# A change to a kernel

A Trainium2 kernel in raw Bass. Each change is traced through the code before it is run; then its result is given, and at the end why.

## The inputs

From the reference program:

~~~python
D_MODEL = 1024
BATCH = 1
SEQ = 1024
DEPTH = 1
DEC_BATCH = 8
DEC_SEQ = 1
PAST_LEN = 4096
PAGE_SIZE = 128
HEAD_DIM = 64
D_ATTN = D_MODEL // 2
N_HEADS = D_ATTN // HEAD_DIM
D_CONV = D_MODEL - D_ATTN
CONV_WIDTH = 3
WIN_KEYS = 128
DILATIONS = (1, 4, 16)
MAX_WINDOW = WIN_KEYS * max(DILATIONS)
N_GROUPS = 4
EXPERTS_PER_GROUP = 8
N_EXPERTS = N_GROUPS * EXPERTS_PER_GROUP
TOP_K = 2
D_EXPERT = D_MODEL // 2
MOE_BLOCK = 128
EPS = 1e-6
NEG = -1e30
kernel_name = 'hymba_dilated_shortconv_hmoe_step'
_drawn_inputs = setup_inputs
def setup_inputs(seed: int = 0) -> dict:
    key = jax.random.key(seed)
    ks = jax.random.split(key, 20)
    w_buf = min(MAX_WINDOW, PAST_LEN)
    def nrm(k, shape, scale):
        return jax.random.normal(k, shape, jnp.float32) * scale
    def gain(k, shape):
        return 1.0 + 0.01 * jax.random.normal(k, shape, jnp.float32)
    return {
        'x_prompt': nrm(ks[0], (BATCH, SEQ, D_MODEL), 1.0),
        'x_sample': nrm(ks[1], (DEC_BATCH, DEC_SEQ, D_MODEL), 1.0),
        'cache_k': nrm(ks[2], (DEPTH, DEC_BATCH, w_buf, N_HEADS, HEAD_DIM), 1.0),
        'cache_v': nrm(ks[3], (DEPTH, DEC_BATCH, w_buf, N_HEADS, HEAD_DIM), 1.0),
        'state_conv': nrm(ks[4], (DEPTH, DEC_BATCH, CONV_WIDTH - 1, D_CONV), 1.0),
        'norm_mix': gain(ks[5], (DEPTH, D_MODEL)),
        'w_in': nrm(ks[6], (DEPTH, D_MODEL, 3 * D_ATTN + 3 * D_CONV), D_MODEL ** -0.5),
        'conv_w': nrm(ks[7], (DEPTH, CONV_WIDTH, D_CONV), CONV_WIDTH ** -0.5),
        'norm_out_attn': gain(ks[8], (DEPTH, D_ATTN)),
        'norm_out_conv': gain(ks[9], (DEPTH, D_CONV)),
        'w_out': nrm(ks[10], (DEPTH, D_MODEL, D_MODEL), D_MODEL ** -0.5),
        'norm_ffn': gain(ks[11], (DEPTH, D_MODEL)),
        'w_router_group': nrm(ks[12], (DEPTH, D_MODEL, N_GROUPS), D_MODEL ** -0.5),
        'b_router_group': nrm(ks[13], (DEPTH, N_GROUPS), 0.01),
        'w_router_expert': nrm(ks[14], (DEPTH, D_MODEL, N_EXPERTS), D_MODEL ** -0.5),
        'b_router_expert': nrm(ks[15], (DEPTH, N_EXPERTS), 0.01),
        'w_gate': nrm(ks[16], (DEPTH, N_EXPERTS, D_MODEL, D_EXPERT), D_MODEL ** -0.5),
        'w_up': nrm(ks[17], (DEPTH, N_EXPERTS, D_MODEL, D_EXPERT), D_MODEL ** -0.5),
        'w_down': nrm(ks[18], (DEPTH, N_EXPERTS, D_EXPERT, D_MODEL), D_EXPERT ** -0.5),
        'norm_final': gain(ks[19], (D_MODEL,)),
    }
def setup_inputs(seed=0):
    import zlib
    import numpy as np
    out = dict(_drawn_inputs(seed))
    spreads = {}
    factors = {'norm_mix': 2.959,
     'norm_out_attn': 4.3,
     'norm_out_conv': 4.614,
     'norm_ffn': 3.223,
     'b_router_group': 8.0,
     'b_router_expert': 4.92,
     'norm_final': 5.648}
    for name, (base, spread) in spreads.items():
        noise = np.random.default_rng([zlib.crc32(name.encode()), seed]).standard_normal(out[name].shape)
        drawn = base * np.exp(spread * noise) if base else spread * noise
        out[name] = __import__('jax').numpy.asarray(drawn.astype(out[name].dtype))
    for name, factor in factors.items():
        out[name] = (out[name] * factor).astype(out[name].dtype)
    return out
~~~

## The kernel

This version passes the check below. Parts that the changes do not touch are left out, as marked.

~~~python
from contextlib import ExitStack
import numpy as np
import concourse.bass as bass
from concourse import mybir
F32 = mybir.dt.float32
F32R = mybir.dt.float32r
I32 = mybir.dt.int32
ALU = mybir.AluOpType
ACT = mybir.ActivationFunctionType
X = mybir.AxisListType.X
P = 128
D = 1024
KD = D // P
SEQ = 1024
NS = 8
NTOK = SEQ + NS
NT = SEQ // P + 1
NQ = SEQ // P
# ... lines 19 to 27 left out
CLS = P // STRIDE
# ... lines 29 to 31 left out
NE = 32
NGRP = 4
# ... lines 34 to 36 left out
HEAD = 64
TAIL = SLOTS - HEAD
QUART = 256
FIRST = NGRP
LAST = NGRP
EARLY = 4
MID = NE - FIRST
LIGHT = 9 + LAST
HEAVY = MID - LIGHT
MORE = -(-(NTOK + TAIL) // SLOTS) - 1
OVER = (2 * NTOK + LIGHT * TAIL) // SLOTS + 1
NCOL = FIRST + OVER
# ... lines 49 to 56 left out
def rows(t):
    return P if t < NQ else NS
KNOWN = NTOK - 2 * P
def token_row(t):
    return P * (t - 2) if t >= 2 else KNOWN + P * t
# ... lines 62 to 87 left out
def program(nc, a):
    with ExitStack() as ctx:
        def sb(name, shape, dt=F32):
            return ctx.enter_context(nc.sbuf_tensor(name, shape, dt))
        def sem(name):
            return ctx.enter_context(nc.semaphore(name))
        base = -(-nc.sbuf_base // 32) * 32
        def at(name, offset, shape, dt=F32):
            return nc.alloc_sbuf_tensor_at(name, [P] + list(shape), dt, offset=base + offset)[:]
# ... lines 97 to 104 left out
        XRES, WEI, TMP, END = 10112, 47104, 194560, 212832
        TENTH = 210784
# ... lines 107 to 117 left out
        gates = keep("gates", [2, NT])
        gidx = keep("gidx", [NCOL], I32)
        sidx = keep("sidx", [NCOL], I32)
# ... lines 121 to 126 left out
        ident, ramp = cst[:, 0:P], cst[:, P:2 * P]
        before, ones = cst[:, 2 * P:3 * P], cst[:, 3 * P:4 * P]
# ... lines 129 to 131 left out
        half_of, quarter_of = (cst[:, 4 * P + 2 * NT + i:4 * P + 2 * NT + i + 1] for i in (1, 2))
# ... lines 133 to 188 left out
        xres = at("xres", XRES, [NT, D])
# ... lines 190 to 242 left out
        def unit(i):
            return WEI + 16384 * i
        RING = (0, 6, 7, 2, 4, 1, 3, 5, None, 8)
        ring = [at(f"expert_w{i}", TENTH if u is None else unit(u), [2 * HALF]) for i, u in enumerate(RING)]
        def by_rows(w):
            return w.rearrange("p (k n) -> p k n", k=KD)
# ... lines 249 to 257 stand in the diff
        sidx_t = pack("sidx_tail", [NCOL], I32)
        gmid = pack("gidx_mid", [MID], I32)
        smid = pack("sidx_mid", [MID], I32)
        smid_t = pack("sidx_mid_tail", [MID], I32)
        emid = pack("expert_mid", [MID], I32)
        r_key = pack("r_load", [MID])
# ... lines 264 to 279 left out
        xg = pack("x_rows", [D])
        xg_first = at("x_rows_first", MISC, [D])
        xT = pack("xT", [KD, SLOTS])
        y_head = pack("y_halves", [D // 2])
        y_tail = pack("y_quarters", [QUART])
# ... lines 285 to 305 stand in the diff
        y_halves = y_d.rearrange("r (h c) -> (r h) c", h=2)
        y_quarters = y_d.rearrange("r (q c) -> (r q) c", q=4)
# ... lines 308 to 387 left out
        class Flow:
            def __init__(self, tag):
                self.rows_in = sem(f"{tag}_rows_in")
                self.sent = sem(f"{tag}_sent")
# ... lines 392 to 394 left out
                self.head_done = sem(f"{tag}_head_done")
# ... lines 396 to 399 left out
                self.tail_hid = sem(f"{tag}_tail_hid")
# ... lines 401 to 403 left out
                self.y_done = sem(f"{tag}_y_done")
                self.tail_out = sem(f"{tag}_tail_out")
                self.y_out = sem(f"{tag}_y_out")
                self.staged = sem(f"{tag}_staged")
                self.held = sem(f"{tag}_held")
        first = Flow("expert")
        landed = [sem(f"weights_in{i}") for i in range(len(RING))]
        more_in = sem("more_in")
        sorted_in = sem("experts_sorted")
# ... lines 413 to 424 stand in the diff
        fin_out = sem("fin_out")
        out_sent = [sem(f"out_sent{s}") for s in range(NO)]
# ... lines 427 to 470 left out
        def unload_queries(scale, i, n, ps):
            cols = columns_of("q", n)
# ... lines 473 to 543 left out
        rank_at = list(range(HEAVY, HEAVY + EARLY))
# ... lines 545 to 550 left out
        TAILS = tails[NE]
# ... lines 552 to 577 left out
        def _(sp):
# ... lines 579 to 639 left out
            for emptied, last in ((act_emptied, taken["act"]), (dve_emptied, taken["dve"])):
                sp.wait_ge(emptied, last)
# ... lines 642 to 649 left out
            for k in range(KD):
# ... lines 651 to 653 left out
                    sp.wait_ge(o_ready, 4)
# ... lines 655 to 662 stand in the diff
            sp.dma_start(wr, a["w_router"]).then_inc(router_in, 16)
            sp.dma_start(gffn_k, a["gain_ffn"]).then_inc(router_in, 16)
            sp.dma_start(rbias, a["b_router"].partition_broadcast(P)).then_inc(router_in, 16)
            for t in turn[1:3] + turn[0:1] + turn[3:NT]:
# ... lines 667 to 670 left out
                src = a["x_prompt"][t * P:(t + 1) * P, :] if t < NQ else a["x_sample"]
                sp.dma_start(xres[0:rows(t), t, :], src).then_inc(xres_in[t], 16)
            def load_weights(i, of={}):
# ... lines 674 to 676 left out
                else:
                    if b not in of:
                        pick = rank_at[b - FIRST]
                        of[b] = sp.value_load(emid[0:1, pick:pick + 1], min_val=0, max_val=NE - 1)
                    where = bass.ds(of[b] * P, P)
                for h in range(2):
                    sp.dma_start(ring[i % len(RING)][:, h * HALF:(h + 1) * HALF],
                                 a[f"w_{kind}"][where, h * HALF:(h + 1) * HALF]).then_inc(landed[i % len(RING)], 16)
# ... lines 685 to 704 left out
            for i in range(len(RING), len(items)):
                kind, b = items[i - len(RING)]
                if kind == "down":
                    sp.wait_ge(first.y_done, b + 1)
                elif heavy[b]:
                    sp.wait_ge(first.tail_done, tails[b] + 1)
                else:
                    sp.wait_ge(first.head_done, b + 1)
                if items[i][1] == FIRST:
                    sp.wait_ge(sorted_in, 1)
# ... lines 715 to 734 stand in the diff
                    for kind, place in (("gate", 2), ("up", 3), ("down", 4)):
                        for h in range(2):
# ... lines 737 to 754 stand in the diff
            sp.wait_ge(kn_out, 16 * MA * 4)
        @block.tensor
        def _(pe):
            mm = nc.tensor.matmul
            pe.wait_ge(pool_step, 1)
            pe.wait_ge(norm_in, 16)
            for half in range(2):
                ins = mm(bank(4 + half), ones_row, gmix_row[:, half * 512:(half + 1) * 512], start=True, stop=True)
            ins.then_inc(gmix_spread, 1)
            pe.wait_ge(const_in, 16)
            def keep_clock(n, out, width):
                for _ in range(n):
                    mm(out[:, 0:width], ident, cst[:, 0:width], start=True, stop=True, skip_group_check=True)
            keep_clock(2, bank(6), 256)
            def proj(g):
# ... lines 770 to 789 left out
                else:
# ... lines 791 to 797 left out
                    cols = columns_of(kind, n)
# ... lines 799 to 931 left out
            def weigh_values(n):
# ... lines 933 to 952 left out
                for chunk in range(far_chunks(i)):
                    keys = far_keys(i, chunk)
                    probs = pt[n % 2][0:keys, 2 + chunk, :, :].rearrange("p (h e) q -> p h e q", h=2)
                    for c in range(STRIDE):
                        cols = slice(CLS * c, CLS * (c + 1))
# ... lines 958 to 1090 left out
            def turn_places():
# ... lines 1092 to 1095 left out
                ins.then_inc(placed_turned, 1)
# ... lines 1097 to 1133 left out
            def head_gate_up(f, n, gate, gate_in, up, up_in, uses, behind=None, warm=0):
# ... lines 1135 to 1149 left out
                ins.then_inc(f.head_done, 1)
            def tail_gate_up(f, m, gate, up):
                if not isinstance(m, int) or m > 0:
                    pe.wait_ge(f.tail_hid, m)
# ... lines 1154 to 1159 left out
            def turn_hidden(f, n, m):
# ... lines 1161 to 1163 left out
                pe.wait_ge(f.tail_hid, m + 1)
# ... lines 1165 to 1173 left out
            def tail_down(f, t, w, hT):
                if not isinstance(t, int) or t > 0:
                    pe.wait_ge(f.tail_out, 2 * t)
# ... lines 1177 to 1182 left out
            def down(f, n, t, w, w_in, uses, hT, between=None):
# ... lines 1184 to 1189 left out
                if not isinstance(n, int) or n > 0:
                    pe.wait_ge(f.y_out, 2 * n)
                for m in range(DE // P):
                    for half in range(2):
                        ins = mm(bank(2)[HEAD * half:HEAD * (half + 1), :], hT[:, m, 0:HEAD],
                                 w[:, m, half * 512:(half + 1) * 512], start=(m == 0), stop=(m == DE // P - 1),
                                 skip_group_check=True)
                ins.then_inc(f.y_done, 1)
# ... lines 1198 to 1212 left out
                turn_hidden(first, b, tails[b])
                turn_next_rows(b)
# ... lines 1215 to 1224 stand in the diff
                    down_of(b - 1, lambda: turn_next_rows(b))
                    if heavy[b]:
                        turn_hidden(first, b, tails[b])
                    else:
                        turn_hidden_head(first, b)
# ... lines 1230 to 1236 stand in the diff
                pe.wait_ge(first.y_out, 2 * NE)
                place_further()
                with pe.Fori(0, more, 1) as o:
                    n = pe.snap(o + NE)
                    loads = pe.snap(96 * o + 96)
                    t = pe.snap(o + TAILS)
# ... lines 1243 to 1245 left out
                    head_gate_up(first, n, gate, more_in, up, more_in, (loads, loads))
                    tail_gate_up(first, t, gate, up)
# ... lines 1248 to 1271 stand in the diff
            ps = group_psum(g)
            if kind == "k":
                return copy(kT[:, i, n * TC:(n + 1) * TC], ps[:, 0:TC])
            if kind == "rows":
                return copy(srow[:, i, :], ps[0:NS, :])
            if kind == "v":
                return copy(vT[i % 2][:, n * TC:(n + 1) * TC], ps[:, 0:TC])
            if kind == "vn":
                return copy(srow[:, 2, i * P:(i + 1) * P], ps[0:NS, 0:P])
        @block.scalar
        def _(act):
# ... lines 1283 to 1287 left out
            def square_sum(t):
# ... lines 1289 to 1291 left out
                nc.scalar.activation(std_x[0:w, t:t + 1], ssq_x[0:w, t:t + 1], ACT.Sqrt, bias=eps[0:w, :],
                                     scale=1.0 / D).then_inc(std_ready, 1)
            def upper_weights(t):
# ... lines 1295 to 1298 left out
                nc.scalar.copy(w_hi[t % 2], w_raw[t % 3]).then_inc(w_hi_ready, 1)
            def store_turned(turned, name, m, count, out):
                act.wait_ge(blocks_turned, count)
                for b in range(P // 32):
                    cols = slice(m * P + 32 * b, m * P + 32 * (b + 1))
# ... lines 1304 to 1312 left out
            for g, (kind, i, n) in enumerate(groups):
# ... lines 1314 to 1350 left out
                if tiles.index((kind, i)) == VALUES_AT + NS // 2 - 1:
                    act.wait_ge(spv_used, NS)
                    nc.scalar.copy(kv[:, 0, 0:NS * P], bank(4, 2)).then_inc(sample_copied, 1)
# ... lines 1354 to 1362 left out
            def copy_pT(n):
                if n >= 2:
                    act.wait_ge(pv_done, n - 1)
                for g in units_of(n, "act"):
                    keys, cols = unit_area(g)
                    act.wait_ge(pT_ready, g + 1)
                    nc.scalar.copy(pt[n % 2].rearrange("p s k q -> p s (k q)")[0:keys, units[g][1], 0:cols],
                                   unit_psum(g)[0:keys, 0:cols]).then_inc(pT_act, 1)
# ... lines 1371 to 1387 left out
            def hold_sample():
# ... lines 1389 to 1392 left out
                nc.scalar.copy(s_held[1], bank(SAMPLE_BANK)[:, P:512]).then_inc(sample_held, 1)
            def bring_sample():
# ... lines 1395 to 1397 left out
                nc.scalar.copy(bank(SAMPLE_BACK)[:, P:512], s_held[1]).then_inc(sample_held, 1)
            def roots_both():
                act.wait_ge(s_attn, 5)
                for p in range(2):
                    w = rows(turn[p])
                    cols = slice(2 * p, 2 * p + 2)
# ... lines 1404 to 1411 left out
            def squares(p, parts=(0, 1, 2, 3)):
# ... lines 1413 to 1423 left out
                cols = slice(t * P, t * P + w)
# ... lines 1425 to 1459 left out
            def root_ffn(p):
# ... lines 1461 to 1466 left out
                nc.scalar.activation(std_f[0:w, c:c + 1], ssq_f[0:w, c:c + 1], ACT.Sqrt, bias=eps[0:w, :],
                                     scale=1.0 / D).then_inc(std_f_ready, 1)
# ... lines 1469 to 1487 left out
            def copy_rows(f, n, slots=SLOTS):
                for half in range(2):
                    act.wait_ge(f.xT_ready, 2 * n + (half + 1))
                    turned = bank(4 + half).rearrange("p (k i r) -> p k r i", k=4, i=32)
                    nc.scalar.copy(xT[:, 4 * half:4 * half + 4, 0:slots].rearrange("p k (r i) -> p k r i", i=32),
                                   turned[:, :, 0:slots // 32, :]).then_inc(f.xT_done, 1)
            def silu_head(f, n):
                act.wait_ge(f.head_done, n + 1)
                if not isinstance(n, int) or n > 0:
                    act.wait_ge(f.head_hid, n)
                nc.scalar.activation(sg[0:HEAD, :], bank(0)[HEAD:P, :], ACT.Silu).then_inc(f.head_silu, 1)
            def silu_tail(f, t):
                act.wait_ge(f.tail_done, t + 1)
                if not isinstance(t, int) or t > 0:
                    act.wait_ge(f.tail_hid, t)
                nc.scalar.activation(sg[HEAD:P, 0:QUART], bank(1)[0:HEAD, 0:QUART], ACT.Silu).then_inc(f.tail_silu, 1)
# ... lines 1504 to 1512 stand in the diff
            nc.scalar.activation(r_g, r_g, ACT.Exp)
            nc.scalar.activation(r_v, r_v, ACT.Exp).then_inc(gexp_ready, 1)
            act.wait_ge(out_misc, 16 * 4)
            for b in range(NE):
# ... lines 1517 to 1523 stand in the diff
                    copy_tail_y(first, tails[b - 1])
                if b + 1 < NE:
                    copy_rows(first, b + 1, SLOTS if heavy[b + 1] else HEAD)
                if b >= 1:
# ... lines 1528 to 1541 stand in the diff
                    copy_rows(first, n)
                    silu_head(first, n)
# ... lines 1544 to 1565 stand in the diff
                    act.wait_ge(fin_out, i - 1)
                nc.scalar.activation(std_f[0:w, c:c + 1], ssq_f[0:w, c:c + 1], ACT.Sqrt, bias=eps[0:w, :],
                                     scale=1.0 / D).then_inc(fin_std, 1)
# ... lines 1569 to 1572 left out
        def _(dve):
# ... lines 1574 to 1603 left out
            def own_scores():
# ... lines 1605 to 1607 left out
                vec.tensor_tensor(sscore[0:NS, 3, :].rearrange("p (b h) -> p b h", b=NS),
                                  ssm.rearrange("p (b h) -> p b h", b=NS),
                                  own_sum.unsqueeze(1).broadcast_to([NS, NS, H]), ALU.add).then_inc(scored, 1)
            def conv(m):
# ... lines 1612 to 1621 left out
                vec.tensor_copy(uout[:, m, :], u[:, SEQ:NTOK + 2]).then_inc(u_ready, 1)
# ... lines 1623 to 1719 left out
            def copy_pT(n):
                if n >= 2:
                    dve.wait_ge(pv_done, n - 1)
                for g in units_of(n, "dve"):
                    keys, cols = unit_area(g)
                    dve.wait_ge(pT_ready, g + 1)
                    vec.tensor_copy(pt[n % 2].rearrange("p s k q -> p s (k q)")[0:keys, units[g][1], 0:cols],
                                    unit_psum(g)[0:keys, 0:cols]).then_inc(pT_dve, 1)
# ... lines 1728 to 1737 left out
            def lower_wo(k):
                dve.wait_ge(wo_hi_ready, k + 1)
                vec.scalar_tensor_tensor(out=wo_lo[:, :, k, :], in0=wo_raw[k % 4].rearrange("p (h n) -> p h n", h=2),
                                         scalar=gout[:, k:k + 1], in1=wo_hi[:, :, k, :].bitcast(F32), op0=ALU.mult,
                                         op1=ALU.subtract).then_inc(wo_ready, 1)
# ... lines 1743 to 1882 left out
            def rows_known(e):
                tab = bank(7)[:, e:e + 1]
                row, drop = r_row, r_tab2[:, 0:1]
# ... lines 1886 to 1890 left out
                vec.tensor_copy(gi_s, row).then_inc(routed, 1)
            def choose_rows(p, e):
# ... lines 1893 to 1898 left out
                vec.scalar_tensor_tensor(out=spread(chosen[p % 2][0:w, :]), in0=in_turn(ramp[0:w, :]),
                                         scalar=unchosen[p % 2][0:w, :],
                                         in1=in_turn(ranks_of(p)[0:w, e:e + 1].broadcast_to([w, P])),
                                         op0=ALU.add, op1=ALU.is_equal).then_inc(chosen_ready, 1)
            def slots_of(p):
# ... lines 1904 to 1919 left out
                for c in range(2):
                    vec.tensor_scalar(spread(hot_slot[c][0:w, :]), in_turn(ramp[0:w, :]), r_r[0:w, c, t:t + 1],
                                      r_val[0:w, c:c + 1], ALU.is_equal, ALU.mult).then_inc(hot_ready, 1)
# ... lines 1923 to 1936 left out
            vec.tensor_tensor(wr, wr, gffn_k.unsqueeze(2).broadcast_to([P, KD, NR]), ALU.mult).then_inc(wr_ready, 1)
# ... lines 1938 to 2006 left out
            def sort(ins):
                sort_steps[0] += 1
                ins.then_inc(sort_step, 1)
                dve.wait_ge(sort_step, sort_steps[0])
# ... lines 2011 to 2025 left out
            def sort_experts():
                dve.wait_ge(placed_turned, 1)
# ... lines 2028 to 2060 left out
            def destinations():
# ... lines 2062 to 2064 left out
                last = r_mid[:, 0:NGRP]
# ... lines 2066 to 2089 left out
                vec.tensor_copy(first_table(sidx), first_of_groups(r_tab[:, 1, :])).then_inc(sorted_in, 1)
# ... lines 2091 to 2106 left out
            def list_ends():
                step(vec.tensor_scalar(r_list[0:1, :], r_list[0:1, :], float(NE - 1), None, ALU.min))
                vec.tensor_copy(oexp[0:1, 0:OVER], r_list[0:1, :]).then_inc(end_step, 1)
# ... lines 2110 to 2118 left out
            def table_further():
# ... lines 2120 to 2164 left out
                over_step(vec.tensor_copy(gidx[:, FIRST:NCOL], o_tab[:, 0, :]))
                for part, (pieces, piece, idx) in enumerate(((2, half_of, sidx), (4, quarter_of, sidx_t))):
                    dests_of(bank(5 + part)[:, 0:OVER], o_tab[:, 1, :], o_tab2, over_step)
                    over_step(piece_of(o_tab[:, 0, :], o_tab[:, 1, :], pieces, piece))
                    over_step(vec.tensor_copy(idx[:, FIRST:NCOL], o_tab[:, 0, :]))
            def hidden_head(f, n):
# ... lines 2171 to 2173 left out
                vec.tensor_tensor(hid[0:HEAD, :], bank(0)[0:HEAD, :], sg[0:HEAD, :], ALU.mult).then_inc(f.head_hid, 1)
            def hidden_tail(f, t):
                dve.wait_ge(f.tail_silu, t + 1)
                vec.tensor_tensor(hid[HEAD:P, 0:QUART], bank(1)[HEAD:P, 0:QUART], sg[HEAD:P, 0:QUART], ALU.mult
                                  ).then_inc(f.tail_hid, 1)
            def copy_hidden(f, n, hT, slots=P):
                dve.wait_ge(f.hT_ready, n + 1)
                turned = bank(6).rearrange("p (m t) -> p m t", m=DE // P)
                vec.tensor_copy(hT[:, :, 0:slots], turned[:, :, 0:slots]).then_inc(f.hT_done, 1)
# ... lines 2183 to 2202 stand in the diff
                    copy_tail_y(first, tails[b - 1])
                early = b == 0 or heavy[b] and heavy[b - 1]
# ... lines 2205 to 2208 left out
                if b >= 1:
                    if 2 <= b < NE - 1:
                        dve.wait_ge(first.sent, 16 * (b - 1))
                    copy_head_y(first, b - 1, into)
                if not early:
                    copy_hidden(first, b, hT[b % 2], P if heavy[b] else HEAD)
# ... lines 2215 to 2219 left out
                if b == 2:
                    table_by_rank(smid, r_tab[:, 1, :])
# ... lines 2222 to 2232 left out
                    list_experts(0, OVER // 2)
                if b == 14:
# ... lines 2235 to 2259 stand in the diff
                    t = dve.snap(o + TAILS)
                    col = dve.snap(o + FIRST)
                    stage(si_s, sidx, col)
# ... lines 2263 to 2265 left out
                    hidden_tail(first, t)
                    dve.wait_ge(first.held, 2 * o + 1)
# ... lines 2268 to 2312 stand in the diff
                gp.indirect_dma_start(y_quarters, bass.IndirectOffsetOnAxis(ap=idx, axis=0), y_tail, None,
                                      bounds_check=8 * NTOK - 1, oob_is_err=False).then_inc(sent, 16)
# ... lines 2315 to 2320 left out
            gp.tensor_tensor(w_lo[0], w_raw[0], w_hi[0].bitcast(F32), ALU.subtract).then_inc(w_ready, 1)
            pool.wait_ge(x_in[NQ % NXT], 16 * (NQ // NXT) + 16)
            for n in range(2 * NS):
# ... lines 2324 to 2328 left out
                for r, d in enumerate(DIL):
# ... lines 2330 to 2342 left out
            def store_h2(p):
                t = turn[p]
                pool.wait_ge(h2_ready, p + 1)
                gp.dma_start(h2_d[token_row(t):token_row(t) + rows(t), :], h2[p % 2][0:rows(t), :]
# ... lines 2347 to 2359 left out
            pool.wait_ge(h2_out[1], 16 * 4)
            pool.wait_ge(routed, 2)
# ... lines 2362 to 2375 stand in the diff
                if b >= 2:
                    n = b - 2
                    if heavy[n]:
# ... lines 2379 to 2391 stand in the diff
                with pool.Fori(0, more, 1) as o:
# ... lines 2393 to 2395 left out
                    pool.wait_ge(first.tail_out, 2 * o + (2 * TAILS + 2))
                    pool.wait_ge(first.y_out, 2 * o + (2 * NE + 2))
# ... lines 2398 to 2404 stand in the diff
    "y_prompt": (SEQ, D), "y_sample": (NS, D), "k_prompt": (SEQ, DA), "v_prompt": (SEQ, DA),
# ... lines 2406 to 2445 left out
~~~

## The check

Each version is built for the chip and then run in the instruction-level simulator with its race detector on. The run must end, and the outputs must be finite and agree with the reference within bounds. A version can fail by a data race, a semaphore race, a deadlock, NaN or inf, wrong values, a read of memory that it has not written, or a refusal by the build. The simulator fills memory that was never written with NaN and refuses most reads of bytes that still belong to an earlier tile. The race detector takes semaphore waits and drains, with what follows from them, as order. Queue order serves between TensorE's matmuls and transposes, except in the row-tile case below; on another engine it does not order a compute instruction's write after an earlier compute instruction's read, whatever the distance. It also counts as data races, when nothing orders them, two engines on one PSUM bank and 32-partition quadrant, reads included; two matmuls from different row tiles of one tiling mode into one bank and quadrant; and two Pool instructions in which different Q7 cores both read or both write the same 16 partitions, the cores being counted from each operand's start partition. A wait on an engine's compute instruction covers its earlier compute instructions. Most reads of SBUF or PSUM bytes last written under another tensor's name are refused, padding included.

## Change 1, to the kernel above

~~~diff
--- before.py
+++ after.py
@@ -249,9 +249,13 @@
         def by_hidden(w):
             return w.rearrange("p (m n) -> p m n", m=DE // P)
         gfin = at("gfin", unit(8), [D])
-        MIXED, MIXED_AT_ONCE = 6, 4
-        gate_diag = [at(f"gate_diag{k}", unit(8) + 4096 + 4 * P * k, [P]) for k in range(MIXED)]
-        fin_order = [6, 0, 7, 1, 2, 3, 4, 5, 8]
+        IN_PSUM, AT_ONCE = (0, 1, 4), 4
+        EARLY_SECOND, AHEAD_SECOND = 6, 4
+        added_at = [t for t in range(NT) if t not in IN_PSUM]
+        def first_by(t):
+            return 1 + NT + t + 1
+        def second_by(t):
+            return 1 + 2 * NT + t + 1
         pack = Pack(TMP + 12672, TENTH)
         r_count = pack("r_count", [NE])
         r_exc = pack("r_further_start", [NE])
@@ -285,21 +289,25 @@
         r_tab = pack("r_tab", [3, NE])
         hT = [pack("hT1", [DE // P, P])]
         pack = Pack(SROW, SROW + 12 * DA)
-        y_second_last = at("y_halves_second_last", unit(6), [D // 2])
+        y_last = at("y_last_two", unit(0), [D])
+        slot_to = [at(f"slot_to_token{t}", unit(0) + 4096 + 4 * P * t, [rows(t)]) for t in range(NT)]
         hid = pack("hid", [DE])
         sg = pack("silu_gate", [DE])
         hT = [pack("hT0", [DE // P, P])] + hT
-        NY, NO = 8, 4
-        yt = [at(f"y_tile{s}", unit((0, 3)[s // 4]) + 4096 * (s % 4), [D]) for s in range(NY)]
-        ot = [at(f"out_tile{s}", unit(5) + 4096 * s, [D]) for s in range(NO)]
+        NO = 4
+        yt = [at(f"y_tile{s}", unit((3, 5)[s // 4]) + 4096 * (s % 4), [D]) for s in range(NQ)] + [at("y_tile8", TENTH, [D])]
+        ot = [at(f"out_tile{s}", unit(7) + 4096 * s, [D]) for s in range(NO)]
         fjunk = at("fjunk", unit(8) + 8192, [D])
-        total_at = [unit(7) + 4096 * t for t in range(4)] + [unit(2) + 4096 * t for t in range(4)] + [unit(6) + 4096]
+        total_at = [unit(6) + 4096 * t for t in range(4)] + [TENTH + 4096 * t for t in range(1, 4)]
+        total_at += [unit(8) + 4096, unit(8) + 12288]
         totals = [at(f"total{t}", total_at[t], [D]) for t in range(NT)]
         psum = ctx.enter_context(nc.psum_tensor("psum", [P, 8 * 512], F32))
         def bank(b, n=1):
             return psum[:, 512 * b:512 * (b + n)]
         def mixed_in(t):
-            return bank(2 * (t % MIXED_AT_ONCE), 2)
+            return bank((4, 0, 6, 2)[t % AT_ONCE], 2)
+        def gates_along(t):
+            return bank((7, 3, 1)[t // 4])[:, P * (t % 4):P * (t % 4) + rows(t)]
         h2_d = nc.dram_tensor("h2_rows", [NTOK, D], F32, kind="Internal").ap()
         q_d = nc.dram_tensor("q_rows", [NS, DA], F32, kind="Internal").ap()
         y_d = nc.dram_tensor("y_rows", [2 * NTOK, D], F32, kind="Internal").ap()
@@ -413,12 +421,11 @@
         placed_in = sem("placed_in")
         placed_turned = sem("placed_turned")
         sort_step = sem("sort_step")
-        y_in = [sem(f"y_in{s}") for s in range(NY)]
+        y_in = [sem(f"y_in{s}") for s in range(NT)]
         y_cleared = sem("y_cleared")
         end_step = sem("end_step")
         back_in = sem("back_in")
         back_added = sem("back_added")
-        second_last_sent = sem("second_last_sent")
         fin_res = sem("fin_res")
         mixed = sem("mixed")
         fin_std = sem("fin_std")
@@ -655,8 +662,10 @@
                 if k >= 4:
                     sp.wait_ge(wo_ready, k - 3)
                 sp.dma_start(wo_raw[k % 4], a["w_out"][k * P:(k + 1) * P, :]).then_inc(wo_in[k % 4], 16)
-            for c in range(NT):
-                sp.dma_start(y_d[P * c:P * c + rows(c), :], a["zeros"][0:rows(c), :]).then_inc(y_cleared, 16)
+            for choice in range(2):
+                for c in range(NT):
+                    row = NTOK * choice + P * c
+                    sp.dma_start(y_d[row:row + rows(c), :], a["zeros"][0:rows(c), :]).then_inc(y_cleared, 16)
             sp.wait_ge(pv_done, LAST_FAR)
             sp.dma_start(gffn, a["norm_ffn"].partition_broadcast(P)).then_inc(router_in, 16)
             sp.wait_ge(sample_held, 2)
@@ -715,20 +724,23 @@
                 load_weights(i)
             def load_y(t, c, landed):
                 row = c * NTOK + token_row(t)
-                sp.dma_start(yt[t % NY][0:rows(t), :], y_d[row:row + rows(t), :]).then_inc(landed, 16)
+                sp.dma_start(yt[t][0:rows(t), :], y_d[row:row + rows(t), :]).then_inc(landed, 16)
             sp.wait_ge(first.sent, 16 * (NE - LAST))
             sp.wait_ge(first.tail_sent, 16 * TAILS)
+            sp.wait_ge(first.head_done, NE - 2)
+            sp.wait_ge(first.y_done, NE - 3)
+            for t in range(NT):
+                load_y(t, 0, y_in[t])
+            sp.wait_ge(first.sent, 16 * (NE - 2))
+            for t in range(NT):
+                sp.wait_ge(end_step, first_by(t))
+                load_y(t, 1, y_in[t])
             sp.wait_ge(first.head_done, NE - 1)
-            for t in range(NY):
-                load_y(t, 0, y_in[t])
             sp.dma_start(gfin, a["norm_final"].partition_broadcast(P)).then_inc(norm_in, 16)
-            sp.wait_ge(end_step, 2)
-            load_y(NY, 0, y_in[0])
             sp.wait_ge(first.y_done, NE)
             sp.wait_ge(end_step, 1)
             more = sp.value_load(oexp[0:1, OVER:OVER + 1], min_val=0, max_val=OVER)
             with sp.If(more > 0):
-                sp.wait_ge(end_step, NT + 1)
                 with sp.Fori(0, more, 1) as o:
                     e = sp.value_load(oexp[0:1, bass.ds(o, 1)], min_val=0, max_val=NE - 1)
                     sp.wait_ge(first.y_done, o + NE)
@@ -737,18 +749,13 @@
                             sp.dma_start(ring[place][:, h * HALF:(h + 1) * HALF],
                                          a[f"w_{kind}"][bass.ds(e * P, P), h * HALF:(h + 1) * HALF]).then_inc(more_in, 16)
                 sp.wait_ge(all_sent, 1)
-                for t in range(NY):
+                sp.wait_ge(end_step, second_by(EARLY_SECOND - 1))
+                for t in range(NT):
+                    sp.wait_ge(y_in[t], 32)
                     load_y(t, 0, back_in)
-                sp.wait_ge(back_added, 1)
-                load_y(NY, 0, back_in)
                 sp.wait_ge(back_added, NT)
-            sp.wait_ge(first.sent, 16 * (NE - 1))
-            sp.wait_ge(second_last_sent, 16)
-            for t in fin_order[0:NY]:
-                sp.wait_ge(end_step, max(t, NY * (t == 0)) + 2)
-                load_y(t, 1, y_in[t])
-            sp.wait_ge(mixed, 1)
-            load_y(NY, 1, y_in[0])
+                for t in range(NT):
+                    load_y(t, 1, back_in)
             for o in range(NO):
                 sp.wait_ge(out_sent[o], 16 * len(range(o, NT, NO)))
             sp.wait_ge(out_misc, 16 * 4)
@@ -1215,10 +1222,21 @@
             def down_of(b, between=None):
                 down(first, b, tails[b] if heavy[b] else None, weights_of("down", b), *landing_of("down", b), hT[b % 2],
                      between)
+            def turn_gates():
+                pe.wait_ge(end_step, 1)
+                pe.wait_ge(first.tail_hid, TAILS)
+                pe.wait_ge(first.tail_out, 2 * TAILS)
+                for t in range(NT):
+                    w = rows(t)
+                    ins = mm(gates_along(t), gates[0:w, 1, t:t + 1].broadcast_to([w, P]), ident[0:w, 0:w],
+                             start=True, stop=True)
+                ins.then_inc(placed_turned, 1)
             gate_up(0)
             turn_both(0)
             gate_up(1)
             for b in range(1, NE):
+                if b == NE - 2:
+                    turn_gates()
                 if heavy[b] and heavy[b - 1]:
                     down_of(b - 1, lambda: turn_both(b))
                 else:
@@ -1230,7 +1248,6 @@
                 if b + 1 < NE:
                     gate_up(b + 1)
             down_of(NE - 1)
-            keep_clock(6, bank(0), 512)
             pe.wait_ge(end_step, 1)
             more = pe.value_load(oexp[0:1, OVER:OVER + 1], min_val=0, max_val=OVER)
             with pe.If(more > 0):
@@ -1248,24 +1265,28 @@
                     turn_hidden(first, n, t)
                     down(first, n, t, w, more_in, loads, hT[0])
                     pe.wait_ge(first.y_out, 2 * n + 2)
-                pe.wait_ge(back_added, NT)
-            pe.wait_ge(first.y_out, 2 * NE)
-            pe.wait_ge(end_step, NT + 1)
-            def mix_residual(k):
+                pe.wait_ge(back_added, NT + EARLY_SECOND)
+            def take_total(t):
+                pe.wait_ge(end_step, second_by(t))
                 for half in range(2):
                     cols = slice(half * 512, (half + 1) * 512)
-                    mm(mixed_in(k)[:, cols], ident, totals[k][:, cols], start=True, stop=False)
-            for k in range(MIXED_AT_ONCE):
-                mix_residual(k)
-            pe.wait_ge(end_step, NT + 1 + MIXED)
-            for k in range(MIXED):
-                if k >= MIXED_AT_ONCE:
-                    pe.wait_ge(fin_out, fin_order.index(k - MIXED_AT_ONCE) + 1)
-                    mix_residual(k)
-                pe.wait_ge(y_in[k], 48 if k == 0 else 32)
+                    mm(mixed_in(t)[0:rows(t), cols], ident[0:rows(t), 0:rows(t)], totals[t][0:rows(t), cols],
+                       start=True, stop=False)
+            pe.wait_ge(end_step, 1 + NT)
+            take_total(0)
+            take_total(1)
+            pe.wait_ge(first.y_out, 2 * NE)
+            for t in range(NT):
+                if t >= AT_ONCE:
+                    if t - AT_ONCE in IN_PSUM:
+                        pe.wait_ge(fin_out, t - AT_ONCE + 1)
+                    else:
+                        pe.wait_ge(fin_res, added_at.index(t - AT_ONCE) + 1)
+                    if t in IN_PSUM:
+                        take_total(t)
                 for half in range(2):
                     cols = slice(half * 512, (half + 1) * 512)
-                    ins = mm(mixed_in(k)[:, cols], gate_diag[k], yt[k][:, cols], start=False, stop=True)
+                    ins = mm(mixed_in(t)[0:rows(t), cols], slot_to[t], y_last[:, cols], start=(t not in IN_PSUM), stop=True)
                 ins.then_inc(mixed, 1)
         def unload_group(eng, copy, g):
             kind, i, n = groups[g]
@@ -1504,9 +1525,9 @@
             def copy_tail_y(f, t):
                 act.wait_ge(f.tail_y_done, t + 1)
                 nc.scalar.copy(y_tail[0:HEAD, :], bank(3)[0:HEAD, 0:QUART]).then_inc(f.tail_out, 1)
-            def copy_head_y(f, n, y_head=y_head):
+            def copy_head_y(f, n, into=y_head[0:HEAD, :]):
                 act.wait_ge(f.y_done, n + 1)
-                nc.scalar.copy(y_head[0:HEAD, :], bank(2)[0:HEAD, :]).then_inc(f.y_out, 1)
+                nc.scalar.copy(into, bank(2)[0:HEAD, :]).then_inc(f.y_out, 1)
             act.wait_ge(h2_out[1], 16 * 4)
             copy_rows(first, 0)
             act.wait_ge(gd_ready, 1)
@@ -1517,7 +1538,7 @@
                 silu_head(first, b)
                 if heavy[b]:
                     silu_tail(first, tails[b])
-                into = y_second_last if b == NE - 1 else y_head
+                into = y_last[HEAD:P, 0:512] if b == NE - 1 else y_head[0:HEAD, :]
                 if b >= 1 and heavy[b - 1]:
                     if 2 <= b < NE - 1:
                         act.wait_ge(first.tail_sent, 16 * tails[b - 1])
@@ -1528,14 +1549,12 @@
                     if 2 <= b < NE - 1:
                         act.wait_ge(first.sent, 16 * (b - 1))
                     copy_head_y(first, b - 1, into)
-            act.wait_ge(first.sent, 16 * (NE - 2))
-            copy_head_y(first, NE - 1)
+            copy_head_y(first, NE - 1, y_last[0:HEAD, 0:512])
             act.wait_ge(end_step, 1)
             more = act.value_load(oexp[0:1, OVER:OVER + 1], min_val=0, max_val=OVER)
             with act.If(more > 0):
-                act.wait_ge(first.sent, 16 * (NE - 1))
+                act.wait_ge(first.sent, 16 * (NE - 2))
                 act.wait_ge(first.tail_sent, 16 * TAILS)
-                act.wait_ge(second_last_sent, 16)
                 with act.Fori(0, more, 1) as o:
                     n = act.snap(o + NE)
                     t = act.snap(o + TAILS)
@@ -1544,22 +1563,22 @@
                     silu_tail(first, t)
                     copy_tail_y(first, t)
                     copy_head_y(first, n)
-                    act.wait_ge(first.sent, 16 * n)
+                    act.wait_ge(first.sent, 16 * o + 16 * (NE - 1))
                     act.wait_ge(first.tail_sent, 16 * t + 16)
             nc.scalar.activation(stat[0:1, 83:84], stat[0:1, 82:83], ACT.Sqrt)
             def store_out(i):
-                t = fin_order[i]
+                t = i
                 act.wait_ge(fin_out, i + 1)
                 dst = a["y_prompt"][P * t:P * (t + 1), :] if t < NQ else a["y_sample"]
                 nc.scalar.dma_start(dst, ot[i % NO][0:rows(t), :]).then_inc(out_sent[i % NO], 16)
-            for i, t in enumerate(fin_order):
-                w = rows(t)
+            for i in range(NT):
+                t, w = i, rows(i)
                 c = i % 2
-                if t < MIXED:
+                if t in IN_PSUM:
                     act.wait_ge(mixed, t + 1)
-                    total = mixed_in(t)
+                    total = mixed_in(t)[0:w, :]
                 else:
-                    act.wait_ge(fin_res, t - MIXED + 1)
+                    act.wait_ge(fin_res, added_at.index(t) + 1)
                     total = totals[t][0:w, :]
                 step(nc.scalar.activation(fjunk[0:w, :], total, ACT.Square, accum_out=ssq_f[0:w, c:c + 1]))
                 if i >= 2:
@@ -2183,20 +2202,52 @@
             def copy_tail_y(f, t):
                 dve.wait_ge(f.tail_y_done, t + 1)
                 vec.tensor_copy(y_tail[HEAD:P, :], bank(3)[HEAD:P, 0:QUART]).then_inc(f.tail_out, 1)
-            def copy_head_y(f, n, y_head=y_head):
+            def copy_head_y(f, n, into=y_head[HEAD:P, :]):
                 dve.wait_ge(f.y_done, n + 1)
-                vec.tensor_copy(y_head[HEAD:P, :], bank(2)[HEAD:P, :]).then_inc(f.y_out, 1)
+                vec.tensor_copy(into, bank(2)[HEAD:P, :]).then_inc(f.y_out, 1)
             def stage(dst, src, blk):
                 return vec.tensor_scalar(dst, src[:, bass.ds(blk, 1)], 0.0, None, ALU.add)
+            def place_slots():
+                to = r_key[:, 0:NT]
+                dest, even = r_key[:, NT:NT + 1], r_key[:, NT + 1:NT + 2]
+                last, second_last = rank_at[NE - 1 - FIRST], rank_at[NE - 2 - FIRST]
+                vec.tensor_copy(dest[0:HEAD, :], smid[0:HEAD, last:last + 1])
+                sort(vec.tensor_copy(dest[HEAD:P, :], smid[HEAD:P, second_last:second_last + 1]))
+                sort(vec.tensor_tensor(even, dest, half_of, ALU.subtract))
+                for t in range(NT):
+                    ins = vec.tensor_scalar(to[:, t:t + 1], even, 0.5, -float(NTOK + token_row(t)), ALU.mult, ALU.add)
+                sort(ins)
+                dve.wait_ge(placed_turned, 2)
+                for t in range(NT):
+                    vec.scalar_tensor_tensor(out=slot_to[t], in0=ramp[:, 0:rows(t)], scalar=to[:, t:t + 1],
+                                             in1=gates_along(t), op0=ALU.is_equal, op1=ALU.mult).then_inc(end_step, 1)
+            def add_choice(t, c):
+                w = rows(t)
+                total = totals[t][0:w, :]
+                return vec.scalar_tensor_tensor(out=total, in0=yt[t][0:w, :], scalar=gates[0:w, c, t:t + 1],
+                                                in1=total if c else xres[0:w, t, :], op0=ALU.mult, op1=ALU.add)
+            def add_first():
+                for t in range(NT):
+                    dve.wait_ge(y_in[t], 16)
+                    add_choice(t, 0).then_inc(end_step, 1)
+            def add_second(t):
+                dve.wait_ge(end_step, first_by(t))
+                dve.wait_ge(y_in[t], 32)
+                add_choice(t, 1).then_inc(end_step, 1)
             count_all()
             finish_gates()
             dve.wait_ge(out_misc, 16 * 4)
             vec.memset(hid[HEAD:P, QUART:DE], 0.0).then_inc(gates_ready, 1)
             for b in range(NE):
+                if b == NE - 1:
+                    place_slots()
+                    add_first()
+                    for t in range(AHEAD_SECOND):
+                        add_second(t)
                 hidden_head(first, b)
                 if heavy[b]:
                     hidden_tail(first, tails[b])
-                into = y_second_last if b == NE - 1 else y_head
+                into = y_last[HEAD:P, 512:D] if b == NE - 1 else y_head[HEAD:P, :]
                 if b >= 1 and heavy[b - 1]:
                     if 2 <= b < NE - 1:
                         dve.wait_ge(first.tail_sent, 16 * tails[b - 1])
@@ -2235,25 +2286,14 @@
                     list_experts(OVER // 2, OVER)
                 if b == 16:
                     list_ends()
-            def add_choice(t, c):
-                w = rows(t)
-                total = totals[t][0:w, :]
-                return vec.scalar_tensor_tensor(out=total, in0=yt[t % NY][0:w, :], scalar=gates[0:w, c, t:t + 1],
-                                                in1=total if c else xres[0:w, t, :], op0=ALU.mult, op1=ALU.add)
-            for t in range(NT):
-                dve.wait_ge(y_in[t % NY], 16 * (t // NY) + 16)
-                add_choice(t, 0).then_inc(end_step, 1)
-                if t == 3:
-                    dve.wait_ge(first.sent, 16 * (NE - 2))
-                    copy_head_y(first, NE - 1)
-            for k in range(MIXED):
-                vec.tensor_scalar(gate_diag[k], ident, gates[:, 1, k:k + 1], None, ALU.mult).then_inc(end_step, 1)
+            for t in range(AHEAD_SECOND, EARLY_SECOND):
+                add_second(t)
+            copy_head_y(first, NE - 1, y_last[0:HEAD, 512:D])
             dve.wait_ge(end_step, 1)
             more = dve.value_load(oexp[0:1, OVER:OVER + 1], min_val=0, max_val=OVER)
             with dve.If(more > 0):
-                dve.wait_ge(first.sent, 16 * (NE - 1))
+                dve.wait_ge(first.sent, 16 * (NE - 2))
                 dve.wait_ge(first.tail_sent, 16 * TAILS)
-                dve.wait_ge(second_last_sent, 16)
                 table_further()
                 with dve.Fori(0, more, 1) as o:
                     n = dve.snap(o + NE)
@@ -2268,45 +2308,49 @@
                     copy_hidden(first, n, hT[0])
                     copy_tail_y(first, t)
                     copy_head_y(first, n)
-                    dve.wait_ge(first.sent, 16 * n)
+                    dve.wait_ge(first.sent, 16 * o + 16 * (NE - 1))
                     dve.wait_ge(first.tail_sent, 16 * t + 16)
                     dve.wait_ge(first.held, 2 * o + 2)
-                dve.wait_ge(back_in, 16 * NY)
+                dve.wait_ge(back_in, 16 * NT)
                 for t in range(NT):
-                    if t == NY:
-                        dve.wait_ge(back_in, 16 * NT)
                     add_choice(t, 0).then_inc(back_added, 1)
                 dve.wait_ge(back_added, NT)
-            def add_experts(t):
-                dve.wait_ge(y_in[t % NY], 16 * (t // NY) + (48 if t % NY == 0 else 32))
-                add_choice(t, 1).then_inc(fin_res, 1)
+                dve.wait_ge(back_in, 32 * NT)
+                for t in range(EARLY_SECOND):
+                    add_choice(t, 1).then_inc(back_added, 1)
+                dve.wait_ge(back_added, NT + EARLY_SECOND)
+            def prepare(t):
+                w = rows(t)
+                if t >= EARLY_SECOND:
+                    add_second(t)
+                if t not in IN_PSUM:
+                    dve.wait_ge(mixed, t + 1)
+                    dve.wait_ge(end_step, second_by(t))
+                    vec.tensor_tensor(totals[t][0:w, :], mixed_in(t)[0:w, :], totals[t][0:w, :], ALU.add).then_inc(fin_res, 1)
             def finish(i):
-                t = fin_order[i]
-                w = rows(t)
+                t, w = i, rows(i)
                 c = i % 2
-                total = mixed_in(t) if t < MIXED else totals[t][0:w, :]
+                total = mixed_in(t)[0:w, :] if t in IN_PSUM else totals[t][0:w, :]
                 dve.wait_ge(fin_std, i + 1)
                 step(vec.reciprocal(rst_f[0:w, c:c + 1], std_f[0:w, c:c + 1]))
                 if i >= NO:
                     dve.wait_ge(out_sent[i % NO], 16 * (i // NO))
                 vec.scalar_tensor_tensor(out=ot[i % NO][0:w, :], in0=total, scalar=rst_f[0:w, c:c + 1],
                                          in1=gfin[0:w, :], op0=ALU.mult, op1=ALU.mult).then_inc(fin_out, 1)
-            dve.wait_ge(end_step, NT + 1)
             dve.wait_ge(norm_in, 32)
-            add_experts(MIXED)
-            for i, t in enumerate(fin_order):
+            prepare(0)
+            prepare(1)
+            for i in range(NT):
+                if i + 2 < NT:
+                    prepare(i + 2)
                 finish(i)
-                if t == MIXED:
-                    add_experts(MIXED + 1)
-                if t == MIXED - 2:
-                    add_experts(MIXED + 2)
         @block.gpsimd
         def _(pool):
             gp = nc.gpsimd
             def fetch(f, idx, xg=xg, known=NTOK):
                 gp.indirect_dma_start(xg, None, h2_d[0:known, :], bass.IndirectOffsetOnAxis(ap=idx, axis=0),
                                       bounds_check=known - 1, oob_is_err=False).then_inc(f.rows_in, 16)
-            def send_head(idx, sent, y_head=y_head):
+            def send_head(idx, sent):
                 gp.indirect_dma_start(y_halves, bass.IndirectOffsetOnAxis(ap=idx, axis=0), y_head, None,
                                       bounds_check=4 * NTOK - 1, oob_is_err=False).then_inc(sent, 16)
             def send_tail(idx, sent):
@@ -2362,14 +2406,14 @@
             def column_of_block(b, ends, mid):
                 c = b if fixed(b) else rank_at[b - FIRST]
                 return (ends if fixed(b) else mid)[:, c:c + 1]
-            for b in range(NE + 2):
+            for b in range(NE):
                 if b + 1 < NE:
                     pool.wait_ge(first.xT_ready, 2 * b + 2)
                     if b + 1 == FIRST:
                         pool.wait_ge(sorted_in, 3)
                     fetch(first, column_of_block(b + 1, gidx, gmid))
                 if b == 2:
-                    pool.wait_ge(y_cleared, 16 * NT)
+                    pool.wait_ge(y_cleared, 32 * NT)
                     pool.wait_ge(sorted_in, 2)
                 if b == FIRST + 2:
                     pool.wait_ge(sorted_in, 5)
@@ -2379,13 +2423,9 @@
                         pool.wait_ge(first.tail_out, 2 * tails[n] + 2)
                         send_tail(column_of_block(n, sidx_t, smid_t), first.tail_sent)
                     pool.wait_ge(first.y_out, 2 * n + 2)
-                    if n == NE - 2:
-                        send_head(column_of_block(n, sidx, smid), second_last_sent, y_second_last)
-                    else:
-                        send_head(column_of_block(n, sidx, smid), first.sent)
-            pool.wait_ge(first.sent, 16 * (NE - 1))
+                    send_head(column_of_block(n, sidx, smid), first.sent)
+            pool.wait_ge(first.sent, 16 * (NE - 2))
             pool.wait_ge(first.tail_sent, 16 * TAILS)
-            pool.wait_ge(second_last_sent, 16)
             pool.wait_ge(end_step, 1)
             more = pool.value_load(oexp[0:1, OVER:OVER + 1], min_val=0, max_val=OVER)
             with pool.If(more > 0):
@@ -2398,7 +2438,7 @@
                     hold(94)
                     send_tail(si_t, first.tail_sent)
                     send_head(si_s, first.sent)
-                    pool.wait_ge(first.sent, 16 * o + 16 * NE)
+                    pool.wait_ge(first.sent, 16 * o + 16 * (NE - 1))
                     pool.wait_ge(first.tail_sent, 16 * o + (16 * TAILS + 16))
             gp.memset(stat[0:1, 95:96], 0.0).then_inc(all_sent, 1)
 _OUT = {
~~~

### Trace

1. Hunks in order.
- Layout: `gate_diag` and `fin_order` go; `IN_PSUM=(0,1,4)`, `added_at=[2,3,5,6,7,8]`, `first_by(t)=t+11`, `second_by(t)=t+20` (NT=9) arrive.
- Buffers: `y_last` at unit(0), `slot_to` at unit(0)+4096 up to +4096+512·8+32; `yt` in units 3, 5 and TENTH; `ot` in unit 7; totals in unit 6, TENTH+4096.., unit 8.
- PSUM: `mixed_in(t)` pairs 4-5, 0-1, 6-7, 2-3; `gates_along` banks 7, 3, 1.
- SP: clears 2·NTOK rows; early loads of both choices; the `more` branch reloads through `back_in`.
- PE: `turn_gates` before block 30, `take_total`, final mixing.
- ACT/DVE: the last two heads go into `y_last`; `place_slots`, `add_first`, `add_second`, `prepare`.
- Pool: loop of NE, last sends dropped, `sent` counts one lower.

2. Sizes. D=1024, so `[D]` is 4096 bytes and a unit 16384. Does TENTH hold the new tiles? `ring` slot 8 is `[2*HALF]` at TENTH=210784. `END`=212832, only 2048 bytes above TENTH. If `at` adds base to offset, `yt[8]` covers 210784..214880, and `total_at` places TENTH+4096, +8192, +12288, the last ending at 227168 plus base. A weight tile of one unit also occupies TENTH..227168, so `[2*HALF]` already reaches that end. 2*HALF is D·DE/128 = 4096 floats = 16384 bytes. The new tiles end exactly where the ring tile ends, so no growth.

3. Ring lifetimes. Items are presumably gate, up, down per block, ten slots; 96 items, so the last ten are items 86..95. Slot of item i is i%10: 93→3 (unit 2), 94→4 (unit 4), 95→5 (unit 1) are block 31's; 90→0 (unit 0), 91→1 (unit 6), 92→2 (unit 7) are block 30's; 87→7 (unit 5), 88→8 (TENTH), 89→9 (unit 8) are block 29's; 86→6 (unit 3) is down of block 28. The exact item order stands in left-out lines, but the old code agrees: gfin in unit 8 after head_done NE-1, `yt` in units 0 and 3.

4. Are `yt` loads ordered after the weight readers? Units 3, 5, TENTH hold down 28, gate 29, up 29. `sp.wait_ge(first.head_done, NE - 2)` is 30, so gate and up of block 29 are done; `first.y_done, NE - 3` is 29, so down 28 is done. Blocks 28..31 are the light `LAST`, so no tail reads gate 29. Closed. gfin in unit 8 (down 29) loads after `head_done` NE-1 = 31, block 30's gate_up. PE order runs `down_of(b-1)` for b=30 before gate_up(31), and gate_up(30) comes at the end of iteration b=29, before down(29). So head_done 31 can be reached before down 29? Iteration b=29: down 28, then gate_up(30), giving head_done 31. Down 29 comes in iteration 30, after it. That would let gfin overwrite unit 8 while down 29 still waits.

5. Correction to step 4 by what precedes gfin on SP: before it stand `sp.wait_ge(first.sent, 16 * (NE - 2))` and `end_step, first_by(t)`. sent 480 means 30 heads sent, n = 0..29, and head 29 follows y_out 60, copied from bank 2 after y_done 30, which is down 29. Closed: unit 8 is free.

6. Pool sends: blocks b=2..31 send n=0..29, 30 increments = 16·30. Heads 30 and 31 are never scattered but mixed from `y_last`. SP's second choice loads after sent 480 and tail_sent all. The first-choice loads stand after sent 16·28 only. Do heads 28 and 29 write first-choice rows? The old code loaded choice 0 at `NE - LAST` too, so the last LAST blocks are second-choice group blocks; fixed blocks hold first choices. The scheme is: MID are sorted by rank, and the lightest are last. First-choice blocks are `FIRST` = 4 per... here fixed(b) is b<4; MID=28 blocks are experts. Rows of the last four could be first-choice were they not bounded, but `sent 16*28` was the old condition for the same choice-0 rows; the added first-choice reads are of the same rows with the same count, so that ordering is unchanged. A missing token's zero comes from clearing.

7. Clearing: choice 0..1, rows NTOK·choice + P·c, 18 DMAs, y_cleared 288; Pool waits `32 * NT` = 288. The old code cleared rows 0..NTOK-1 only. This suggests second-choice rows were always all written; now those of blocks 30 and 31 are not, so clearing is needed and gives zeros. Old first-choice clearing fits drops there. Closed.

8. `place_slots`: dest partitions 0..63 get `smid` of last, 64..127 of second last. `y_last[0:HEAD]` holds block 31, `y_last[HEAD:P]` block 30: ACT writes columns 0:512 from bank 2 rows 0..63, DVE columns 512:1024 from rows 64..127. In iteration b=31 `into` is `y_last[HEAD:P, ...]` for n=30. ACT shifts start 0 to 64, DVE for block 31 from 64 to 0; partition-shifted copies already occur (`silu_head`). smid is row·2+half; dest−half_of = 2·row, ×0.5 − (NTOK+token_row(t)) gives the position. half_of must be 0 for partitions 0..63 and 1 above, as its use on y_halves implies. Out-of-range slots match no ramp entry. Is a dropped row harmful? A dropped slot's y could be NaN only if garbage; `is_equal` gives 0·gate and 0·y is finite for computed rows. xg of a dropped fetch keeps older finite rows.

9. `slot_to` memory in unit 0: item 90, gate 30, read by block 30's gate_up, at head_done 31. DVE writes it after `placed_turned` 2, given by `turn_gates` at b=30, in PE order after gate_up(30). Covered. `y_last` ACT write: after y_done 31. Covered. Does `r_key` still serve? The sort ended before, and DVE's own `sort_step` waits order its uses of `r_key`.

10. `turn_gates` banks 7, 3, 1 against other users at b=30: bank 1 tail gate/up, read until `tail_hid TAILS`; bank 3 until `tail_out 2*TAILS`; ACT's silu_tail precedes tail_hid. Bank 7 was used by table work, on DVE until `sorted_in`/list steps; end_step 1 from `list_ends` at b=16 covers earlier DVE work. ACT's last reader of bank 7 is not printed. Operand: `gates[0:w,1,t:t+1].broadcast_to([w,P])` stationary, zero step; output row m, column j = gate[j]. Legal. Nine groups of start=True in a bank: each is one matmul with disjoint columns, so clearing bits loses nothing. placed_turned 2: turn_places gave 1.
Does b=30 gate on DVE circularly? tail_hid and tail_out all come from blocks at most 17 or so. No cycle.

11. DVE order at b=31: `place_slots`, `add_first`, four `add_second`, before `hidden_head(31)`. add_second(0) waits y_in 32, needing sent 480: Pool sends head 29 at b=31 after y_out 60. DVE's copy of head 29 happens in iteration b=30, before. Pool at b=31 has no fetch. ACT's copy 29 in its iteration 30 likewise. PE down 29 needs hidden 29 but nothing of DVE's iteration 31; SP's wait y_done 29 and head_done 30 met. SP `end_step first_by(0)` = 11: 1 + place_slots 9 + 1 = 11. Matches. second_by(t)=1+18+t+1. Matches.

12. Totals: totals[0..3] in unit 6 (item 91, up 30), written in add_first at DVE's iteration 31 after placed_turned 2: up 30 done. totals[4..6] in TENTH (up 29) likewise. totals[7,8] at unit(8)+4096 and +12288: unit 8 holds down 29! `add_first` writes totals[7] after only y_in[7] ≥ 16 and placed_turned 2. y_in first choice needs y_done 29, which is down 28. turn_gates precedes down 29 on PE. But DVE's own program order: iteration b=30 runs `copy_head_y(first, 29)`, waiting y_done 30, before iteration 31. Closed. `ot` in unit 7 (down 30): written in finish after mixed, PE order past down 31. fjunk in unit 8 likewise. `yt` units 3 and 5: closed in step 4. yt[8] ends at TENTH+4096, where totals[4] begins. unit 8: gfin +0, totals[7] +4096, fjunk +8192, totals[8] +12288: disjoint.

13. Mixing. take_total(0) into banks 4-5 and (1) into 0-1 before y_out 64. Banks 0-1: last used by gate_up(31) bank 0, read by ACT and DVE in block 31; PE's turn_hidden_head(31) had to wait for the hidden result, so those reads are done. Bank 1 gates_along(8) was read by place_slots; end_step ≥10 covers. Banks 4-5: xT copies for 31 done before gate_up(31); `dests_of(bank(5+..))` in table_further comes only in the branch, before back_added.
In the branch, banks 0 and 4-5 are finished by back_added. Banks 6-7 for t=2: hT copy of 31 preceded down 31 and gates end_step 10. Banks 2-3 for t=3: after y_out 64. t=2's group starts with start=True. t=4 waits fin_out 1 (finish 0), then take_total(4) waits end_step 24, already early. t=5 (banks 0-1) waits fin_out 2; t=6 waits fin_res index(2)+1=1; t=7 fin_res 2; t=8 fin_out 5. ACT reads of total 0 precede fin_std, which finish waits for.
Cycle? DVE prepares 2 before finish 0 and 3 before finish 1: prepare(4) does nothing; finish(2); prepare(5) runs in iteration 3 after finish(1); mixed 6 needs fin_out 2, done. prepare(6) in iteration 4 before finish(4), mixed 7 needs mixed 6 and fin_res 1. prepare(7) in iteration 5, fin_res 2. prepare(8) in iteration 6, fin_out 5 from iteration 4. No cycle.

14. Data: does PE wait for `slot_to` and `y_last`? end_step ≥10 and y_out 64. For t=3, prepare's tensor_tensor has one PSUM input. end_step for take_total(0): second_by 20. In take_total the second half's region is a separate bank, so start=True stands alone. `mixed` counts 1..9.

15. Branch `more`: head order n from 32, `sent` 16·o+16·31 after each; Pool's base is 480, first overflow gives 496 = 16·31. Matches. Overflow weights go to ring[2..4] (units 7, 2, 4), free of yt, totals and y_last. SP waits second_by(5), reached in DVE before its value_load; back reloads after y_in 32. back_in 144 then 288; the second reload waits back_added 9. back_added 15 ends. add_second 6..8 reuse yt reloaded: prepare waits y_in 32, and back_in 288 passed on DVE. SP's y_in waiting and end_step order hold the first loads. totals[0] rewrite against PE: PE waits back_added before take_total. Good.

16. Forecast: every suspicion found a closing line; the riskiest access is totals[7] in unit 8 while down 29 reads its weights, closed by DVE's `copy_head_y(first, b - 1, into)` in iteration 30 with `y_done` 30. The left-out item order and bank 7's earlier readers leave residual risk. The forecast is a pass.

Verdict before the run: it passes the check (chance of passing: 73 in 100).

### Result

The version passed the check.

## Why change 1 passed

A near version produced NaN or inf:

~~~text
NonfiniteError: y_rows has 16384 nan elements, 12.5%
~~~

From that version to this one:

~~~diff
--- before.py
+++ after.py
@@ -663,6 +663,8 @@
                     sp.wait_ge(wo_ready, k - 3)
                 sp.dma_start(wo_raw[k % 4], a["w_out"][k * P:(k + 1) * P, :]).then_inc(wo_in[k % 4], 16)
-            for c in range(NT):
-                sp.dma_start(y_d[P * c:P * c + rows(c), :], a["zeros"][0:rows(c), :]).then_inc(y_cleared, 16)
+            for choice in range(2):
+                for c in range(NT):
+                    row = NTOK * choice + P * c
+                    sp.dma_start(y_d[row:row + rows(c), :], a["zeros"][0:rows(c), :]).then_inc(y_cleared, 16)
             sp.wait_ge(pv_done, LAST_FAR)
             sp.dma_start(gffn, a["norm_ffn"].partition_broadcast(P)).then_inc(router_in, 16)
@@ -2412,5 +2414,5 @@
                     fetch(first, column_of_block(b + 1, gidx, gmid))
                 if b == 2:
-                    pool.wait_ge(y_cleared, 16 * NT)
+                    pool.wait_ge(y_cleared, 32 * NT)
                     pool.wait_ge(sorted_in, 2)
                 if b == FIRST + 2:
~~~

The easiest place to break is `y_d`'s second-choice rows. The earlier kernel's Pool loop, `for b in range(NE + 2)`, scattered every block's head, so it cleared only the first NTOK rows and second choices were all written. Now the loop is `range(NE)`: it sends n = 0..29, and the last two blocks' outputs stay in `y_last`, to be mixed through `slot_to`. Tokens whose second choice fell there have no row in `y_d`, yet `load_y(t, 1, y_in[t])` still loads whole tiles and `add_second` adds them.

The line that keeps this right is `row = NTOK * choice + P * c` under `for choice in range(2)`: 18 clears, 16 each, 288, matched by `pool.wait_ge(y_cleared, 32 * NT)` before the first scatter. Unsent rows then add zero, and PE supplies the real value.

The near version cleared nine pieces, the first NTOK rows only. Its message counts 16384 NaN in `y_rows` as 12.5%, so 131072 elements were read: one [128, 1024] load, with 16 rows' worth unwritten. The message does not name the load, but the first-choice loads reach only rows below NTOK, all of which the near version cleared, so it is a second-choice one. The rule, that never-written memory is NaN, is the check's, and the message shows it. On a chip, stale row contents would be added instead (not run).

The trace in hindsight. Step 7 decided it: it found that the second-choice rows of blocks 30 and 31 go unwritten, so "clearing is needed and gives zeros"; the near run confirms that.

Step 3 is false: "the old code agrees". With down 29 in unit 8, the old `gfin` load waited only for `head_done` 31, given by gate_up(30), before down 29 in PE order. An order following PE's use (gate 30 in unit 8, down 29 in unit 6) fits the old and new waits; the list itself is left out. Unit contents in steps 4, 5, 9, 12 and 16 rest on that guess, but the waits cover both orders: `head_done` 30 and `y_done` 29 for `yt`, `sent` 480 for `gfin`, `placed_turned` and `y_done` 30 for the `slot_to` tiles and the totals.

Step 10's "at most 17 or so" is low: 4 fixed, 4 early and 15 heavy, with 4 light ones between them, reach block 26, still before 30. Its "Nine groups of start=True in a bank" is false: `gates_along` puts four in bank 7, four in bank 3 and one in bank 1. The argument of one matmul each on disjoint columns still holds. Bank 7's earlier readers and step 6's routing rest on left-out lines; the pass settles these for the simulator.

To carry over. When a change stops scattering some blocks to a DRAM buffer that is still loaded whole, check that every row the loads reach is cleared or written, and that the wait before the first scatter counts all the clears.
